# A change to a kernel

A Trainium2 kernel in Tile. Each change is traced through the code before it is run; then its result is given, and at the end why.

## The inputs

From the reference program:

~~~python
D_MODEL = 1024
BATCH = 1
SEQ = 256
DEPTH = 2
CHUNK = 64
N_A = DEPTH // 2
N_B = DEPTH - N_A
RET_HEADS = 4
RET_QK_DIM = D_MODEL // RET_HEADS
RET_V_DIM = 2 * D_MODEL // RET_HEADS
ROPE_BASE = 10000.0
FOX_HEADS = 16
FOX_HEAD_DIM = D_MODEL // FOX_HEADS
Q_BLOCK = 128
FORGET_BIAS = 3.0
D_FF = 2816
N_EXPERTS = 8
TOP_K = 2
D_FF_EXPERT = 3584
N_DENSE = (DEPTH + 1) // 2
N_MOE = DEPTH // 2
EPS = 1e-6
kernel_name = "yoco_retention_fox_moe_trunk"
_drawn_inputs = setup_inputs
def setup_inputs(seed: int = 0) -> dict:
    key = jax.random.key(seed)
    ks = jax.random.split(key, 32)
    D = D_MODEL
    f32 = jnp.float32
    def nrm(k, shape):
        return jax.random.normal(k, shape, f32)
    def w(k, shape, fan_in, scale=1.0):
        return nrm(k, shape) * (scale * fan_in ** -0.5)
    return {
        "x": nrm(ks[0], (BATCH, SEQ, D)),
        "c": nrm(ks[1], (BATCH, D)),
        "ada_w": w(ks[2], (DEPTH, D, 6 * D), D, 0.5),
        "ada_b": 0.02 * nrm(ks[3], (DEPTH, 6 * D)),
        "norm_g": 1.0 + 0.01 * nrm(ks[4], (DEPTH, 2, D)),
        "ret_w_in": w(ks[5], (N_A, D, 6 * D), D),
        "ret_w_o": w(ks[6], (N_A, 2 * D, D), 2 * D),
        "kv_ada_w": w(ks[7], (D, 2 * D), D, 0.5),
        "kv_ada_b": 0.02 * nrm(ks[8], (2 * D,)),
        "kv_norm_g": 1.0 + 0.01 * nrm(ks[9], (D,)),
        "fox_w_kv": w(ks[10], (D, 2 * D), D),
        "fox_w_f": w(ks[11], (D, FOX_HEADS), D),
        "fox_b_f": FORGET_BIAS + 0.1 * nrm(ks[12], (FOX_HEADS,)),
        "fox_w_qg": w(ks[13], (N_B, D, 2 * D), D),
        "fox_w_o": w(ks[14], (N_B, D, D), D),
        "ffn_w_gate": w(ks[15], (N_DENSE, D, D_FF), D),
        "ffn_w_up": w(ks[16], (N_DENSE, D, D_FF), D),
        "ffn_w_down": w(ks[17], (N_DENSE, D_FF, D), D_FF),
        "router_w": w(ks[18], (N_MOE, D, N_EXPERTS), D),
        "router_b": 0.01 * nrm(ks[19], (N_MOE, N_EXPERTS)),
        "moe_w_gate": w(ks[20], (N_MOE, N_EXPERTS, D, D_FF_EXPERT), D),
        "moe_w_up": w(ks[21], (N_MOE, N_EXPERTS, D, D_FF_EXPERT), D),
        "moe_w_down": w(ks[22], (N_MOE, N_EXPERTS, D_FF_EXPERT, D), D_FF_EXPERT),
        "final_ada_w": w(ks[23], (D, 2 * D), D, 0.5),
        "final_ada_b": 0.02 * nrm(ks[24], (2 * D,)),
        "final_norm_g": 1.0 + 0.01 * nrm(ks[25], (D,)),
    }
def setup_inputs(seed=0):
    import zlib
    import numpy as np
    out = dict(_drawn_inputs(seed))
    spreads = {}
    factors = {'norm_g': 4.051,
     'kv_ada_b': 7.619,
     'kv_norm_g': 8.0,
     'fox_w_f': 3.667,
     'fox_b_f': 8.0,
     'router_b': 4.41,
     'final_norm_g': 34.59,
     'final_ada_b': 2.995}
    for name, (base, spread) in spreads.items():
        noise = np.random.default_rng([zlib.crc32(name.encode()), seed]).standard_normal(out[name].shape)
        drawn = base * np.exp(spread * noise) if base else spread * noise
        out[name] = __import__('jax').numpy.asarray(drawn.astype(out[name].dtype))
    for name, factor in factors.items():
        out[name] = (out[name] * factor).astype(out[name].dtype)
    return out
~~~

## The kernel

This version passes the check below. Parts that the changes do not touch are left out, as marked.

~~~python
from contextlib import ExitStack
from functools import partial
import numpy as np
import concourse.bass as bass
import concourse.tile as tile
from concourse import mybir
from concourse._compat import with_exitstack
F32 = mybir.dt.float32
F32R = mybir.dt.float32r
I32 = mybir.dt.int32
AF = mybir.ActivationFunctionType
OP = mybir.AluOpType
AX = mybir.AxisListType
PSUM = bass.MemoryType.PSUM
D, S, KT, TT = 1024, 256, 8, 2
EPS = 1e-6
RH, CHUNK = 4, 64
FH = 16
DFF, NE, DFE = 2816, 8, 3584
NEG = -1e30
def constants():
    f = np.float32
# ... lines 23 to 41 left out
def trunk(ctx: ExitStack, tc: tile.TileContext, x, c, ada_w, ada_b, norm_g, ret_w_in, ret_w_o,
# ... lines 43 to 46 left out
    mm, vec, act = nc.tensor.matmul, nc.vector, nc.scalar
    def pool(name, bufs=1, **kw):
        return tc.tile_pool(name=name, bufs=bufs, reuse_waits="tile", **kw)
    keep = ctx.enter_context(pool("keep"))
    ps = ctx.enter_context(pool("ps", space=PSUM))
    wp = ctx.enter_context(pool("wp"))
    BANKS = {"mm": 4, "at": 4}
    def bank(shape, name="pm", tag="mm"):
        return ps.tile(shape, F32, tag=tag, bufs=BANKS[tag], name=name)
    def row_bcast(src, offset, n):
        return bass.AP(tensor=src.tensor, offset=src.offset + offset, ap=[[0, 128], [1, n]])
    def rearr(src, offset, pitch, kt, n):
        return bass.AP(tensor=src.tensor, offset=src.offset + offset,
                       ap=[[pitch, 128], [128 * pitch, kt], [1, n]])
    class Ring:
        def __init__(self, tag, dtype, n):
            self.tag, self.dtype, self.n = tag, dtype, 0
            self.base, self.more, self.phase = [(wp, n)], [], None
        def extend(self, p, n, phase):
            self.more, self.phase, self.n = [(p, n)], phase, 0
        def size(self, phase):
            return sum(k for _, k in self.slots(phase))
        def slots(self, phase):
            return (self.more if phase is not None and phase == self.phase else []) + self.base
        def tile(self, shape, phase=None):
            slots = self.slots(phase)
            i = self.n % sum(k for _, k in slots)
            self.n += 1
            for p, k in slots:
                if i < k:
                    return p.tile(shape, self.dtype, tag=self.tag, bufs=k, name=self.tag)
                i -= k
    NR, NW = 4, 6
    rawr, hir, lor = Ring("raw", F32, NR), Ring("whi", F32R, NW), Ring("wlo", F32R, NW)
    class Stream:
        def __init__(self):
            self.items, self.loaded, self.used, self.h = [], 0, 0, 0
            self.raws, self.made, self.spare = {}, [], 2
        def load(self, upto):
            while self.loaded < min(upto, len(self.items)):
                it = self.items[self.loaded]
                raw = rawr.tile(it["shape"], it.get("phase"))
                nc.sync.dma_start(raw, it["src"])
                self.raws[self.loaded] = raw
                self.loaded += 1
        def step(self, later):
# ... lines 93 to 107 left out
            hi = hir.tile(hs, it["phase"])
            act.copy(hi, part)
            lo = lor.tile(hs, it["phase"])
# ... lines 111 to 115 left out
        def done(self):
            del self.raws[self.used]
            self.used += 1
        def fill(self, spare, steps):
            later = []
            while self.used < len(self.items) and steps > 0:
                it = self.items[self.used]
                if "use" not in it and len(self.made) >= hir.size(it["phase"]) - spare:
                    break
                self.step(later)
                steps -= 1
            return later
        def half(self, steps=3):
            while not self.made:
                self.start()
            w = self.made.pop(0)
            later = self.fill(self.spare, steps)
            tick()
            for f in later:
                f()
            return w
        def start(self):
            later = []
            self.step(later)
            for f in later:
                f()
    stream = Stream()
    side, queue = [], []
    def tick():
        for g in side[::-1]:
            if next(g, "end") == "end":
                side.remove(g)
        if queue:
            g = queue.pop(0)
            if next(g, "end") != "end":
                side.append(g)
    def flush():
        while side or queue:
            tick()
    def split(hi, lo, src):
        act.copy(hi, src)
        vec.tensor_tensor(lo, src, hi.bitcast(F32), op=OP.subtract)
# ... lines 158 to 164 left out
    crow = xp.tile([8, 128], F32, name="crow")
    nc.sync.dma_start(crow, c.rearrange("b (k p) -> (b k) p", p=128))
    cm = keep.tile([128, 904], F32, name="cm")
    nc.sync.dma_start(cm[:, :256], misc[:, :256])
    ident, ones, tri, stri, iota = (cm[:, i * 128:(i + 1) * 128] for i in range(5))
    fmask, prio = cm[:, 640:896], cm[:, 896:904]
    xt = xp.tile([128, TT, D], F32, name="xt")
    nc.sync.dma_start(xt, x.rearrange("b (t p) d -> p (b t) d", p=128))
    invd = keep.tile([128, 1], F32, name="invd")
    vec.memset(invd, 1.0 / D)
    epsc = keep.tile([128, 1], F32, name="epsc")
    vec.memset(epsc, EPS)
    csil = keep.tile([128, KT], F32, name="csil")
    vcol = keep.tile([128, 152], F32, name="vcol")
    ng = lambda i: vcol[:, 112 + i * 8:120 + i * 8]
    kvg = vcol[:, 144:152]
    hT = np1.tile([128, KT, S], F32, name="hT")
    wf = keep.tile([128, KT, FH], F32, name="wf")
    bf = keep.tile([128, FH], F32, name="bf")
    rw = keep.tile([128, KT, NE], F32, name="rw")
    rb_ = keep.tile([NE, 1], F32, name="rb_")
    cols, rowp, early_rows = {}, [], []
    def ada_add(acc, raw, kt, kt0=0):
        if kt == kt0:
            vec.tensor_scalar(acc, raw[:, kt % 2, :], csil[:, kt:kt + 1], None, op0=OP.mult)
        else:
            vec.scalar_tensor_tensor(acc, raw[:, kt % 2, :], csil[:, kt:kt + 1], acc, op0=OP.mult, op1=OP.add)
    def ada_acc():
        return np1.tile([128, D], F32, tag="adaacc", bufs=4, name="adaacc")
    def ada_col(acc, key, bias):
# ... lines 195 to 199 left out
        t = keep.tile([128, 8], F32, name=f"ada_{key}")
# ... lines 201 to 204 left out
        vec.tensor_tensor(t, t, bias, op=OP.add)
        cols[key] = t
    def ada_row(acc, key, off, plus, times):
        t = keep.tile([128, D], F32, name=key)
        off_t = rowp[0].tile([128, D], F32, tag="rowb", name="rowb")
# ... lines 210 to 217 left out
        if times is not None:
            g = rowp[0].tile([128, D], F32, tag="rowb", name="rowg")
# ... lines 220 to 225 left out
    def col_sum(m, block, v, start, stop):
        if start and m % 4 == 0:
            pcs.append(bank([128, 4], name="pc", tag="at"))
        mm(pcs[m // 4][:, m % 4:m % 4 + 1], block, v, start=start and m % 4 == 0, stop=stop, skip_group_check=True)
    def first_items(name):
        src, off, pitch, _ = ada_src(0, name)
        acc = first[name] = ada_acc()
        on_pe = (0, 2) if name == "sh1" else ()
        def use(raw, kt):
            if kt in on_pe:
                for m in range(8):
                    col_sum(m, raw[:, kt % 2, m * 128:(m + 1) * 128], csil[:, kt:kt + 1], kt == on_pe[0], False)
                return
            if name == "sc1" or kt < KT - 2:
                ada_add(acc, raw, kt, 1 if 0 in on_pe else 0)
                return
            sl = slice(kt % 2 * 512, kt % 2 * 512 + 512)
            for k in range(2):
                vec.scalar_tensor_tensor(acc[:, sl], raw[:, k, sl], csil[:, KT - 2 + k:KT - 1 + k], acc[:, sl],
                                         op0=OP.mult, op1=OP.add)
        return [dict(src=rearr(src, off + s * 256 * pitch, pitch, 2, D), shape=[128, 2, D],
                     use=lambda raw, k, s=s: use(raw, 2 * s + k)) for s in range(4)]
    ADA = ("sh1", "sc1", "g1", "sh2", "sc2", "g2")
    def ada_src(l, name):
        i = ADA.index(name)
        return ada_w, l * D * 6 * D + i * D, 6 * D, vcol[:, l * 48 + i * 8:l * 48 + i * 8 + 8]
    kept = []
    def gap():
        if kept:
            g = kept.pop(0)
            next(g)
            next(g)
            queue.append(g)
            queue.extend(kept)
            kept.clear()
    def ada_items(src, offset, pitch, finish, keep_back=False, rows=False):
# ... lines 262 to 267 left out
                def late():
                    yield
                    yield
                    yield from finish(hold["acc"])
# ... lines 272 to 279 left out
    def ada_cols(l, name, keep_back=False):
        src, off, pitch, bias = ada_src(l, name)
        return ada_items(src, off, pitch, lambda acc: ada_col(acc, f"{name}_{l}", bias), keep_back)
    def kv_cols(i, key, keep_back=False):
        return ada_items(kv_ada_w, i * D, 2 * D,
                         lambda acc: ada_col(acc, key, vcol[:, 96 + i * 8:104 + i * 8]), keep_back)
    def rows(src, off, pitch, key, bias, plus, times):
        return ada_items(src, off, pitch, lambda acc: ada_row(acc, key, bias, plus, times), rows=True)
    def gain(key, g, name):
        t = keep.tile([128, KT], F32, name=name)
        vec.scalar_tensor_tensor(t, cols[key], 1.0, g, op0=OP.add, op1=OP.mult)
        return t
    K8, K4, K2 = ([128, KT, 256], "n"), ([128, 4, 512], "k"), ([128, 2, D], "n")
    def want(src, offset, pitch, kind, phase=None):
        shape, by = kind
        return [dict(src=rearr(src, offset, pitch, shape[1], shape[2]), shape=shape, by=by, phase=phase)]
    def want4(src, offset, pitch, phase=None):
        return sum((want(src, offset + hf * 512 * pitch, pitch, K4, phase) for hf in range(2)), [])
    def mixed(weights, others, lo, hi):
        res, done = [], 0
        for i, w in enumerate(weights):
            res.append(w)
            upto = min(len(others), max(0, -(-len(others) * (i + 1 - lo) // max(1, hi - lo))))
            res += others[done:upto]
            done = max(done, upto)
        return res + others[done:]
    NJ, EJ = DFF // 256, DFE // 512
# ... lines 307 to 346 left out
    def rsqrt(p, v, shape, name):
        iv = p.tile(shape, I32, name=name + "i", tag="rs_i", bufs=2)
        y = p.tile(shape, F32, name=name + "y", tag="rs_y", bufs=2)
        t = p.tile(shape, F32, name=name + "t", tag="rs_t", bufs=2)
        vec.tensor_scalar(iv, v.bitcast(I32), 1, None, op0=OP.logical_shift_right)
        vec.tensor_scalar(iv, iv, -1.0, 1597463007.0, op0=OP.mult, op1=OP.add)
        g = iv.bitcast(F32)
        for _ in range(3):
# ... lines 355 to 359 left out
    def newton(r, u, v):
        vec.reciprocal(r, v)
        vec.tensor_tensor(u, u, r, op=OP.mult)
        vec.tensor_tensor(u, u, r, op=OP.mult)
        vec.scalar_tensor_tensor(r, u, 1.5, r, op0=OP.add, op1=OP.mult)
    class Norm:
        def __init__(self, p):
            self.p, self.sq, self.n = p, [], 0
            self.st = bank([128, TT], name="st", tag="at")
            self.v = p.tile([128, TT], F32, name="nv")
        def square(self, kt):
            if kt == 0:
                act.activation(self.v[:, 0:1], epsc, AF.Sqrt)
            sq = self.p.tile([128, S], F32, tag="mt", bufs=8, name="sq")
            act.activation(sq, hT[:, kt, :], AF.Square)
            self.sq.append(sq)
        def sum(self, upto=KT):
            while self.n < min(upto, len(self.sq)):
                for t in range(TT):
                    mm(self.st[:, t:t + 1], self.sq[self.n][:, t * 128:(t + 1) * 128], invd,
                       start=(self.n == 0 and t == 0), stop=(self.n == KT - 1), skip_group_check=True)
                self.n += 1
        def finish(self, fillers=(gap, gap)):
# ... lines 383 to 387 left out
            r = p.tile([128, TT], F32, name="nr")
            u = p.tile([128, TT], F32, name="nu")
            vec.tensor_scalar(u, self.st, EPS, -0.5, op0=OP.add, op1=OP.mult)
            newton(r, u, v)
            dg = p.tile([128, TT, 128], F32, name="dg")
# ... lines 393 to 397 left out
        def modulate(self, g, sh, hi, lo=None):
            ts = []
            for kt in range(KT):
                t = self.p.tile([128, S], F32, tag="mt", bufs=8, name="mt")
# ... lines 402 to 411 left out
    def run(gen):
        for _ in gen:
            pass
    PASSES = ((0, 0), (1, 0), (0, 1))
    def proj_b(dst, xs, first=False):
        if first:
            w = [stream.half(), stream.half()]
# ... lines 419 to 430 left out
    def proj_a(dsts, w, xs, kt0, nk, first, last):
        for t, dst in enumerate(dsts):
            for k in range(nk):
                for i, (a, b) in enumerate(PASSES):
                    mm(dst, xs[b][:, kt0 + k, t * 128:t * 128 + 128], w[a][:, k, :],
                       start=(first and k == 0 and i == 0), stop=(last and k == nk - 1 and i == 2))
    def proj_a4(dsts, xs):
        for i in range(4):
            proj_a(dsts, stream.half(), xs, i * 2, 2, i == 0, i == 3)
# ... lines 440 to 455 left out
    def accs():
        return [bank([128, 2, S], name=f"acc{i}") for i in range(4)]
    vrow = xp.tile([128, 2, 128], F32, name="vrow")
# ... lines 459 to 467 left out
    for kt in range(0, KT, 2):
        px = bank([128, 2, S], name="px")
# ... lines 470 to 477 left out
    for _ in range(4):
# ... lines 479 to 484 left out
    for _ in range(5):
# ... lines 486 to 490 left out
    for _ in range(4):
# ... lines 492 to 494 left out
    with ExitStack() as st:
        rp = st.enter_context(rpool("rp"))
        ah = rp.tile([128, KT, S], F32R, name="ah")
        al = rp.tile([128, KT, S], F32R, name="al")
        sh = keep.tile([128, KT], F32, name="ada_sh1_0")
# ... lines 500 to 513 left out
        rot = rp.tile([128, 2, S], F32, name="rot")
# ... lines 515 to 517 left out
        def rotary(name, first=False):
            pq = bank([128, 2, S], name="pq")
            proj_b(pq, xs, first)
            t1 = rp.tile([128, 2, S], F32, tag="rt1", name="rt1")
            t2 = rp.tile([128, 2, S], F32, tag="rt2", name="rt2")
            q = rp.tile([128, 2, S], F32, tag=name, bufs=2, name=name)
            vec.tensor_tensor(t1, pq, rot[:, None, 0, :].to_broadcast([128, 2, S]), op=OP.mult)
            vec.tensor_tensor(t2, pq, rot[:, None, 1, :].to_broadcast([128, 2, S]), op=OP.mult)
            vec.tensor_tensor(q[:, 0, :], t1[:, 0, :], t2[:, 1, :], op=OP.subtract)
            vec.tensor_tensor(q[:, 1, :], t1[:, 1, :], t2[:, 0, :], op=OP.add)
            return q
        def token_major(name, fn):
            dst = [bank([128, 512], name="pa") for _ in range(TT)]
            proj_a4(dst, xs)
            o = rp.tile([128, TT, 512], F32, tag=name, bufs=2, name=name)
            for t in range(TT):
                act.activation(o[:, t, :], dst[t], fn)
            return o
        def mix(h, q, k, v, sg, dec):
# ... lines 537 to 541 left out
            sd = rp.tile([128, 384], F32, tag="sd", bufs=1, name="sd")
# ... lines 543 to 549 left out
            mv = rp.tile([128, TT, 2], F32, tag="mv", bufs=2, name="mv")
            for t in range(TT):
                bs = rp.tile([128, 6], F32, tag="bs", bufs=2, name="bs")
                vec.bn_stats(bs, po[t])
                vec.bn_aggr(mv[:, t, :], bs)
            var = rp.tile([128, TT], F32, tag="var", bufs=2, name="var")
# ... lines 556 to 564 left out
            zh = rp.tile([128, 4, S], F32R, tag="zh", bufs=3, name="zh")
            zl = rp.tile([128, 4, S], F32R, tag="zl", bufs=3, name="zl")
# ... lines 567 to 575 left out
        for h in range(RH):
# ... lines 577 to 582 left out
            dec = rp.tile([128, 384], F32, tag="dec", bufs=2, name="dec")
# ... lines 584 to 598 left out
    with ExitStack() as st:
        fp = st.enter_context(rpool("fp"))
        mh = fp.tile([128, KT, S], F32R, name="mh")
        ml = fp.tile([128, KT, S], F32R, name="ml")
# ... lines 603 to 606 left out
        for j in range(NJ + 1):
            if j < NJ:
                pg = bank([128, 2, S], name="pg", tag="at")
                proj_b(pg, xs, j == 0)
                hd = fp.tile([128, 2, S], F32, tag="hd", bufs=2, name="hd")
# ... lines 612 to 615 left out
                hh = fp.tile([128, 2, S], F32R, tag="hh", bufs=2, name="hh")
                hl = fp.tile([128, 2, S], F32R, tag="hl", bufs=2, name="hl")
# ... lines 618 to 626 left out
    with ExitStack() as st:
        xp2 = st.enter_context(rpool("xp2"))
        kh = xp2.tile([128, KT, S], F32R, tag="kh", name="kh")
        kl = xp2.tile([128, KT, S], F32R, tag="kl", name="kl")
        qh = xp2.tile([128, KT, S], F32R, name="qh")
        ql = xp2.tile([128, KT, S], F32R, name="ql")
# ... lines 633 to 638 left out
        Ft = xp2.tile(S3, F32, name="Ft")
        Fh = xp2.tile([FH, 384], F32R, name="Fh")
        Fl = xp2.tile([FH, 384], F32R, name="Fl")
        nsel = xp2.tile([FH, FH], F32R, name="nsel")
        wfh = xp2.tile([128, KT, FH], F32R, name="wfh")
        wfl = xp2.tile([128, KT, FH], F32R, name="wfl")
        def forget():
# ... lines 646 to 650 left out
            fT = xp2.tile([128, S], F32, tag="fz2", bufs=2, name="fT")[0:FH, :]
# ... lines 652 to 657 left out
            fz, fa, fe, fu, fl, fr = (xp2.tile(S3, F32, name=n) for n in ("fz", "fa", "fe", "fu", "fl", "fr"))
# ... lines 659 to 677 left out
            yield
            pF = bank(S3, name="pF", tag="at")
            mm(pF[:, 0, :], tri, fz[:, 0, :], start=True, stop=True)
            mm(pF[:, 1, :], ones, fz[:, 0, :], start=True, stop=False)
# ... lines 682 to 684 left out
            yield
            pFT = bank([FH, 384], name="pFT", tag="at")
            for i, t in enumerate((0, 0, 1)):
                nc.tensor.transpose(pFT[:, i * 128:(i + 1) * 128], Ft[:, t, :], ident)
            split(Fh, Fl, pFT)
            yield
        def early():
            yield from norm.modulate(Gq, cols["sh1_1"], qh, ql)
        kT = xp2.tile([128, KT, S], F32, name="fkT")
        def keys(j):
            pk = bank([128, 2, S], name="pk")
            proj_b(pk, kv, j == 0)
            act.copy(kT[:, 2 * j:2 * j + 2, :], pk)
        def queries(j):
            pk = bank([128, 2, S], name="pk")
            proj_b(pk, xs)
            q = xp2.tile([128, 2, S], F32, tag="fqT", bufs=2, name="fqT")
            act.activation(q, pk, AF.Copy, scale=0.125)
            return q
        def inverse(sg):
            yield
            for n in range(4):
                part = sg[:, n * 128:(n + 1) * 128]
                vec.tensor_scalar(part, part, 1.0, None, op0=OP.add)
                vec.reciprocal(part, part)
                yield
        def out_gates(j):
            pk = bank([128, 2, S], name="pk")
            proj_b(pk, xs)
            sg = xp2.tile([128, 2, S], F32, tag="fsg", bufs=2, name="fsg")
            act.activation(sg, pk, AF.Exp, scale=-1.0)
            sgs[j] = sg
            side.append(inverse(sg.rearrange("p k n -> p (k n)")))
        def values(n):
            dst = [bank([128, 512], name="pv2") for _ in range(TT)]
            proj_a4(dst, kv)
            for t in range(TT):
                act.copy(vv[:, t, n * 512:(n + 1) * 512], dst[t])
        sgs, os_ = {}, {}
        def head(h, q):
# ... lines 725 to 727 left out
            sel = nsel[:, h:h + 1].to_broadcast([FH, 128])
            pS = bank([128, 384], name="pS", tag="at")
            mm(pS, sel, Fh, start=True, stop=False, skip_group_check=True)
            mm(pS, sel, Fl, start=False, stop=False, skip_group_check=True)
            for t, sl in enumerate((slice(0, 128), slice(128, 384))):
                mm(pS[:, sl], q[b0:b0 + 64, i, t * 128:t * 128 + 128], kT[b0:b0 + 64, kt, 0:t * 128 + 128],
                   start=False, stop=True, skip_group_check=True)
            dm = xp2.tile([128, 384], F32, tag="dm", bufs=4, name="dm")
# ... lines 736 to 739 left out
            mx = xp2.tile([128, 2], F32, tag="mx", bufs=4, name="mx")
            vec.tensor_reduce(mx[:, 0:1], dm[:, 0:128], axis=AX.X, op=OP.max, negate=True)
            vec.tensor_reduce(mx[:, 1:2], dm[:, 128:384], axis=AX.X, op=OP.max, negate=True)
            sm = xp2.tile([128, 2], F32, tag="sm", bufs=4, name="sm")
# ... lines 744 to 749 left out
            yield
            pT = bank([128, 384], name="pT", tag="at")
            for b in range(3):
                nc.tensor.transpose(pT[:, b * 128:(b + 1) * 128], dm[:, b * 128:(b + 1) * 128], ident)
            pts = xp2.tile([128, 384], F32, tag="pts", bufs=2, name="pts")
            act.copy(pts, pT)
            yield
            if h % 2 == 0:
                os_[h // 2] = bank([128, S], name="oT", tag="at")
            oT = os_[h // 2]
            vs = slice(h * 64, h * 64 + 64)
# ... lines 761 to 763 left out
            if h % 2:
                z = xp2.tile([128, S], F32, tag="fz2", bufs=2, name="fz2")
                vec.tensor_tensor(z, oT, sgs[j][:, i, :], op=OP.mult)
                act.copy(fzh[:, h // 2, :], z)
                yield
                vec.tensor_tensor(fzl[:, h // 2, :], z, fzh[:, h // 2, :].bitcast(F32), op=OP.subtract)
            yield
        side.append(early())
        keys(0)
        split(wfh, wfl, wf)
        keys(1)
        keys(2)
        side.append(forget())
        keys(3)
        vv = xp2.tile([128, TT, D], F32, name="vv")
        values(0)
        values(1)
        fzh = xp2.tile([128, KT, S], F32R, tag="kh", name="fzh")
        fzl = xp2.tile([128, KT, S], F32R, tag="kl", name="fzl")
# ... lines 783 to 787 left out
        for j in range(4):
# ... lines 789 to 791 left out
            out_acc(acc, (fzh[:, 2 * j:2 * j + 2, :], fzl[:, 2 * j:2 * j + 2, :]), 2, j == 0, j == 3,
                    cols.get("g1_1"), norm)
    mo = ctx.enter_context(rpool("mo"))
    wp2 = ctx.enter_context(rpool("wp2"))
    rawr.extend(wp2, 5, "moe")
    mth = mo.tile([128, TT, D], F32R, name="mth")
    mtl = mo.tile([128, TT, D], F32R, name="mtl")
    htok = mo.tile([128, TT, D], F32, name="htok")
    gates = mo.tile([128, TT, NE], F32, name="gates")
    posm = mo.tile([128, TT, NE], F32, name="posm")
    flag = mo.tile([128, 1], I32, name="flag")
    stream.load(stream.used + rawr.size("moe"))
    with ExitStack() as st:
        rt = st.enter_context(rpool("rt"))
        strir, onesr = (rt.tile([128, 128], F32R, name=n) for n in ("strir", "onesr"))
        act.copy(strir, stri)
        act.copy(onesr, ones)
        phts = []
        def turn_h(t):
            for n in range(2):
                pm = bank([128, 4, 128], name="pht")
                for k in range(4):
                    nc.tensor.transpose(pm[:, k, :], hT[:, n * 4 + k, t * 128:(t + 1) * 128], ident)
                phts.append((htok[:, t, n * 512:(n + 1) * 512], pm.rearrange("p k n -> p (k n)")))
        norm.finish([partial(turn_h, 0), partial(turn_h, 1)])
        for dst, src in phts[:2]:
            act.copy(dst, src)
        m32 = rt.tile([128, KT, S], F32, name="m32")
        run(norm.modulate(gain("sc2_1", ng(3), "G11"), cols["sh2_1"], m32))
        for dst, src in phts[2:]:
            act.copy(dst, src)
        pl = bank([NE, S], name="pl", tag="at")
        for kt in range(KT):
            mm(pl, rw[:, kt, :], m32[:, kt, :], start=(kt == 0), stop=(kt == KT - 1))
        for f in stream.fill(0, 1):
            f()
        lgT = rt.tile([NE, S], F32, name="lgT")
        act.activation(lgT, pl, AF.Identity, bias=rb_)
        pms = []
        for t in range(TT):
            for n in range(2):
# ... lines 833 to 835 left out
                pm = pm.rearrange("p k n -> p (k n)")
                sl = slice(n * 512, (n + 1) * 512)
                act.copy(mth[:, t, sl], pm)
                pms.append((mtl[:, t, sl], pm, mth[:, t, sl].bitcast(F32)))
        sh3 = [128, TT, NE]
        b8 = lambda a: a[:, :, None].to_broadcast(sh3)
        lg = bank(sh3, name="lg", tag="at")
        for t in range(TT):
            nc.tensor.transpose(lg[:, t, :], lgT[:, t * 128:(t + 1) * 128], ident[0:NE, 0:NE])
        prb = prio[:, None, :].to_broadcast(sh3)
        def top(src, name):
            m = mo.tile([128, TT], F32, name=name + "m")
            vec.tensor_reduce(m, src, axis=AX.X, op=OP.max)
            eq = rt.tile(sh3, F32, name=name + "e")
            vec.tensor_tensor(eq, src, b8(m), op=OP.is_equal)
            vec.tensor_tensor(eq, eq, prb, op=OP.mult)
            pm_ = rt.tile([128, TT], F32, name=name + "p")
            vec.tensor_reduce(pm_, eq, axis=AX.X, op=OP.max)
            oh = mo.tile(sh3, F32, name=name + "o")
            vec.tensor_tensor(oh, eq, b8(pm_), op=OP.is_equal)
            return m, oh
        m1, oh1 = top(lg, "t1")
        lg2 = rt.tile(sh3, F32, name="lg2")
        vec.scalar_tensor_tensor(lg2, oh1, -3e38, lg, op0=OP.mult, op1=OP.add)
        m2, oh2 = top(lg2, "t2")
        sel = rt.tile(sh3, F32R, name="sel")
        vec.tensor_tensor(sel, oh1, oh2, op=OP.add)
        for o, pm, hi in pms[:2]:
            vec.tensor_tensor(o, pm, hi, op=OP.subtract)
        pc = bank([128, 3, NE], name="pcum", tag="at")
        mm(pc[:, 0, :], strir, sel[:, 0, :], start=True, stop=True)
        mm(pc[:, 1, :], onesr, sel[:, 0, :], start=True, stop=False)
        mm(pc[:, 1, :], strir, sel[:, 1, :], start=False, stop=True)
        mm(pc[:, 2, :], onesr, sel[:, 0, :], start=True, stop=False)
        mm(pc[:, 2, :], onesr, sel[:, 1, :], start=False, stop=True)
        vec.scalar_tensor_tensor(posm, pc[:, 0:2, :], 1.0, sel.bitcast(F32), op0=OP.add, op1=OP.mult)
        vec.tensor_scalar(posm, posm, -1.0, None, op0=OP.add)
        P0 = mo.tile([128, TT, 128], F32R, name="P0")
        for t in range(TT):
            vec.tensor_scalar(P0[:, t, :], iota, posm[:, t, 0:1], None, op0=OP.is_equal)
        for o, pm, hi in pms[2:]:
            vec.tensor_tensor(o, pm, hi, op=OP.subtract)
        for f in stream.fill(0, 4):
            f()
        cmax = rt.tile([128, 1], F32, name="cmax")
        vec.tensor_reduce(cmax, pc[:, 2, :], axis=AX.X, op=OP.max)
        vec.tensor_scalar(cmax, cmax, 128.0, None, op0=OP.is_gt)
        vec.tensor_copy(flag, cmax)
    def weigh():
        e2, g1 = (mo.tile([128, TT], F32, name=n) for n in ("e2", "g1"))
        vec.tensor_tensor(e2, m2, m1, op=OP.subtract)
        yield
        act.activation(e2, e2, AF.Exp)
        yield
        vec.tensor_scalar(g1, e2, 1.0, None, op0=OP.add)
        vec.reciprocal(g1, g1)
        vec.tensor_tensor(e2, e2, g1, op=OP.mult)
        t8 = mo.tile(sh3, F32, name="t8")
        vec.tensor_tensor(t8, oh2, b8(e2), op=OP.mult)
        vec.tensor_tensor(gates, oh1, b8(g1), op=OP.mult)
        vec.tensor_tensor(gates, gates, t8, op=OP.add)
        yield
    p1.close()
    g2row = cols["g2row"]
    with ExitStack() as st:
        ep = st.enter_context(pool("ep"))
        gh = ep.tile([128, TT, NE], F32R, name="gh")
        gl = ep.tile([128, TT, NE], F32R, name="gl")
        idr = ep.tile([128, 128], F32R, name="idr")
        act.copy(idr, ident)
        ex = {}
        def gather(e, P=None):
            if P is None:
                P = ep.tile([128, TT, 128], F32R, tag="P", bufs=1, name="P")
                for t in range(TT):
                    vec.tensor_scalar(P[:, t, :], iota, posm[:, t, e:e + 1], None, op0=OP.is_equal)
                yield
            xe = [ep.tile([128, KT, 128], F32R, tag=nm, bufs=2, name=nm) for nm in ("xeh", "xel")]
            ex[e] = d = {"x": xe}
            for i, (src, dst) in enumerate(zip((mth, mtl), xe)):
                for n in range(2):
                    px = bank([128, 4, 128], name="pxe", tag="at")
                    for k in range(4):
                        kt = n * 4 + k
                        for t in range(TT):
                            mm(px[:, k, :], src[:, t, kt * 128:(kt + 1) * 128], P[:, t, :],
                               start=(t == 0), stop=(t == 1))
                    act.copy(dst[:, n * 4:n * 4 + 4, :], px)
                    yield
            if e == 0:
                yield from weigh()
                split(gh, gl, gates)
                yield
            pPT = bank([128, S], name="pPT", tag="at")
            for t in range(TT):
                mm(pPT[:, t * 128:(t + 1) * 128], P[:, t, :], idr, start=True, stop=True)
            d["PT"] = ep.tile([128, S], F32R, tag="PT", bufs=2, name="PT")
            act.copy(d["PT"], pPT)
            yield
            pg = bank([128, 2, NE], name="pgs", tag="at")
            i = 0
            for t in range(TT):
                for g in (gh, gl):
                    mm(pg[:, 0, :], P[:, t, :], g[:, t, :], start=(i == 0), stop=(i == 3))
                    i += 1
            d["gs"] = ep.tile([128, 1], F32, tag="gs", bufs=2, name="gs")
            vec.tensor_copy(d["gs"], pg[:, 0, e:e + 1])
            yield
        def turn(e, j, hd, res):
            yield
            pT = bank([128, 4, 128], name="pTe", tag="at")
            for k in range(4):
                nc.tensor.transpose(pT[:, k, :], hd[:, k * 128:(k + 1) * 128], ident)
            hh = ep.tile([128, 4, 128], F32R, tag="ehh", bufs=2, name="ehh")
            hl = ep.tile([128, 4, 128], F32R, tag="ehl", bufs=2, name="ehl")
            split(hh, hl, pT)
            res += [hh, hl]
        yd = []
        def down(e, j, res):
            if j == 0:
                yd[:] = [bank([128, 512], name="yd", tag="at") for _ in range(2)]
            for hf in range(2):
                for n in range(2):
                    w = stream.half()
                    proj_a([yd[n]], w, res, hf * 2, 2, j == 0 and hf == 0, j == EJ - 1 and hf == 1)
            if j < EJ - 1:
                return
            yh = ep.tile([128, D], F32R, tag="yh", name="yh")
            yl = ep.tile([128, D], F32R, tag="yl", name="yl")
            ys = []
            for n in range(2):
                y = ep.tile([128, 512], F32, tag="y", bufs=2, name="y")
                vec.scalar_tensor_tensor(y, yd[n], ex[e]["gs"], g2row[:, n * 512:(n + 1) * 512],
                                         op0=OP.mult, op1=OP.mult)
                ys.append(y)
            for n, y in enumerate(ys):
                split(yh[:, n * 512:(n + 1) * 512], yl[:, n * 512:(n + 1) * 512], y)
            side.append(scatter(ex[e]["PT"], yh, yl))
        def scatter(PT, yh, yl):
            for n in range(2):
                sl = slice(n * 512, (n + 1) * 512)
                for t in range(TT):
                    yield
                    pz = bank([128, 512], name="psc", tag="at")
                    mm(pz, PT[:, t * 128:(t + 1) * 128], yh[:, sl], start=True, stop=False)
                    mm(pz, PT[:, t * 128:(t + 1) * 128], yl[:, sl], start=False, stop=True)
                    vec.tensor_tensor(htok[:, t, sl], htok[:, t, sl], pz, op=OP.add)
        g0 = gather(0, P0)
        for _ in range(4):
            next(g0)
        side.append(g0)
        todo = None
        for e in range(NE):
            for j in range(EJ):
                if j == EJ - 2 and e < NE - 1:
                    side.append(gather(e + 1))
                pgu = []
                last = e == NE - 1 and j == EJ - 1
                if last:
                    stream.spare = 5
                for _ in range(2):
                    pd = bank([128, 512], name="pgu")
                    proj_a4([pd], ex[e]["x"])
                    pgu.append(pd)
                    if len(pgu) == 1:
                        hd = ep.tile([128, 512], F32, tag="ehd", bufs=2, name="ehd")
# ... lines 1002 to 1004 left out
                if last:
                    side.append(turn(e, j, hd, res))
                if todo:
                    down(*todo)
                if not last:
                    side.append(turn(e, j, hd, res))
                todo = (e, j, res)
        flush()
# ... lines 1013 to 1016 left out
    with tc.If(rv > 0):
        overflow(tc, pool, bank, rawr, ident, iota, posm, gates, mth, mtl, htok, g2row, pick,
                 moe_w_gate, moe_w_up, moe_w_down)
    with ExitStack() as st:
        fn = st.enter_context(pool("fn"))
        ss, v, r, u = (fn.tile([128, TT], F32, name=n) for n in ("fss", "fv", "fr", "fu"))
        act.activation(v[:, 0:1], epsc, AF.Sqrt)
        os = []
        for t in range(TT):
            sq = fn.tile([128, D], F32, tag="fsq", bufs=2, name="fsq")
            act.activation(sq, htok[:, t, :], AF.Square, accum_out=ss[:, t:t + 1])
            o = fn.tile([128, D], F32, tag="fo", bufs=2, name="fo")
            vec.tensor_tensor(o, htok[:, t, :], cols["fscale"], op=OP.mult)
            os.append(o)
        act.activation(v, ss, AF.Sqrt, bias=epsc, scale=1.0 / D)
        vec.tensor_scalar(u, ss, -0.5 / D, -0.5 * EPS, op0=OP.mult, op1=OP.add)
        newton(r, u, v)
        for t, o in enumerate(os):
            for n in range(2):
                sl = slice(n * 512, (n + 1) * 512)
                vec.scalar_tensor_tensor(o[:, sl], o[:, sl], r[:, t:t + 1], cols["fshift"][:, sl],
                                         op0=OP.mult, op1=OP.add)
                nc.sync.dma_start(out[0, t * 128:(t + 1) * 128, sl], o[:, sl])
def overflow(tc, pool, bank, rawr, ident, iota, posm, gates, mth, mtl, htok, g2row, pick,
             moe_w_gate, moe_w_up, moe_w_down):
    nc = tc.nc
    mm, vec, act = nc.tensor.matmul, nc.vector, nc.scalar
    with ExitStack() as st:
        op = st.enter_context(pool("ov"))
        with tc.For_i(0, NE, 1) as e:
            pk = op.tile([128, NE], F32, name="o_pk")
            nc.sync.dma_start(pk, pick[bass.ds(e, 1), :, :].rearrange("o p e -> p (o e)"))
            pe = op.tile([128, TT], F32, name="o_pe")
            ge = op.tile([128, TT], F32, name="o_ge")
            sc = op.tile([128, TT, NE], F32, name="o_sc")
            for src, dst in ((posm, pe), (gates, ge)):
                vec.tensor_tensor(sc, src, pk[:, None, :].to_broadcast([128, TT, NE]), op=OP.mult)
                vec.tensor_reduce(dst, sc, axis=AX.X, op=OP.add)
            vec.tensor_scalar(pe, pe, -128.0, None, op0=OP.add)
            P = op.tile([128, TT, 128], F32, name="o_P")
            for t in range(TT):
                vec.tensor_scalar(P[:, t, :], iota, pe[:, t:t + 1], None, op0=OP.is_equal)
            pg = bank([128, 8], name="o_pg")
            for t in range(TT):
                mm(pg[:, 0:1], P[:, t, :], ge[:, t:t + 1], start=(t == 0), stop=(t == 1))
            gs = op.tile([128, 1], F32, name="o_gs")
            vec.tensor_copy(gs, pg[:, 0:1])
            PT = op.tile([128, S], F32, name="o_PT")
            pp = bank([128, S], name="o_pp")
            for t in range(TT):
                nc.tensor.transpose(pp[:, t * 128:(t + 1) * 128], P[:, t, :], ident)
            vec.tensor_copy(PT, pp)
            xe = op.tile([128, KT, 128], F32, name="o_xe")
            for n in range(2):
                px = bank([128, 4, 128], name="o_px")
                for k in range(4):
                    kt = n * 4 + k
                    i = 0
                    for t in range(TT):
                        for src in (mth, mtl):
                            mm(px[:, k, :], src[:, t, kt * 128:(kt + 1) * 128].bitcast(F32), P[:, t, :],
                               start=(i == 0), stop=(i == 3))
                            i += 1
                vec.tensor_copy(xe[:, n * 4:n * 4 + 4, :], px)
            y = op.tile([128, D], F32, name="o_y")
            vec.memset(y, 0.0)
            for j in range(DFE // 512):
                pgu = []
                for w_ in (moe_w_gate, moe_w_up):
                    pd = bank([128, 512], name="o_pd")
                    for hf in range(2):
                        w = rawr.tile([128, 4, 512])
# ... lines 1089 to 1091 left out
                        for k in range(4):
                            mm(pd, xe[:, hf * 4 + k, :], w[:, k, :], start=(hf == 0 and k == 0),
                               stop=(hf == 1 and k == 3))
                    pgu.append(pd)
                sg = op.tile([128, 512], F32, name="o_sg")
# ... lines 1097 to 1101 left out
                hT = op.tile([128, 4, 128], F32, name="o_hT")
                vec.tensor_copy(hT, pT)
                pd = [bank([128, 512], name="o_py") for _ in range(2)]
                for hf in range(2):
                    w = rawr.tile([128, 2, D])
                    nc.sync.dma_start(w, moe_w_down[0, bass.ds(e, 1), j * 512 + hf * 256:j * 512 + hf * 256 + 256, :]
                                      .rearrange("o (k p) n -> p (o k) n", p=128))
                    for n in range(2):
                        for k in range(2):
                            mm(pd[n], hT[:, hf * 2 + k, :], w[:, k, n * 512:(n + 1) * 512],
                               start=(hf == 0 and k == 0), stop=(hf == 1 and k == 1))
                for n in range(2):
                    sl = slice(n * 512, (n + 1) * 512)
# ... lines 1115 to 1122 left out
_INS = ["x", "c", "ada_w", "ada_b", "norm_g", "ret_w_in", "ret_w_o", "kv_ada_w", "kv_ada_b",
# ... lines 1124 to 1126 left out
def kernel(**inputs):
# ... lines 1128 to 1134 left out
    for name, a in data.items():
        a = np.ascontiguousarray(a)
        arrays[f"in_{name}_dram"] = a
        args.append(nc.dram_tensor(f"in_{name}_dram", a.shape, mybir.dt.from_np(a.dtype),
                                   kind="ExternalInput").ap())
    args.append(nc.dram_tensor("out_0_dram", (1, S, D), F32, kind="ExternalOutput").ap())
# ... lines 1141 to 1145 left out
~~~

## The check

Each version is built for the chip and then run in the instruction-level simulator with its race detector on. The run must end, and the outputs must be finite and agree with the reference within bounds. A version can fail by a data race, a semaphore race, a deadlock, NaN or inf, wrong values, a read of memory that it has not written, or a refusal by the build. The simulator fills memory that was never written with NaN and refuses most reads of bytes that still belong to an earlier tile. Tile gives a tile its slot at its first write; tiles of one tag take their slots in the order in which the code first writes them, while other ready work may be reordered; a deadlock over slots is found when the kernel is built. The race detector takes semaphore waits and drains, with what follows from them, as order. Queue order serves between TensorE's matmuls and transposes, except in the row-tile case below; on another engine it does not order a compute instruction's write after an earlier compute instruction's read, whatever the distance. It also counts as data races, when nothing orders them, two engines on one PSUM bank and 32-partition quadrant, reads included; two matmuls from different row tiles of one tiling mode into one bank and quadrant; and two Pool instructions in which different Q7 cores both read or both write the same 16 partitions, the cores being counted from each operand's start partition. A wait on an engine's compute instruction covers its earlier compute instructions. Most reads of SBUF or PSUM bytes last written under another tensor's name are refused, padding included.

## Change 1, to the kernel above

~~~diff
--- before.py
+++ after.py
@@ -793,7 +793,7 @@
                     cols.get("g1_1"), norm)
     mo = ctx.enter_context(rpool("mo"))
     wp2 = ctx.enter_context(rpool("wp2"))
-    rawr.extend(wp2, 5, "moe")
+    rawr.extend(wp2, 4, "moe")
     mth = mo.tile([128, TT, D], F32R, name="mth")
     mtl = mo.tile([128, TT, D], F32R, name="mtl")
     htok = mo.tile([128, TT, D], F32, name="htok")
@@ -870,9 +870,10 @@
         mm(pc[:, 2, :], onesr, sel[:, 1, :], start=False, stop=True)
         vec.scalar_tensor_tensor(posm, pc[:, 0:2, :], 1.0, sel.bitcast(F32), op0=OP.add, op1=OP.mult)
         vec.tensor_scalar(posm, posm, -1.0, None, op0=OP.add)
-        P0 = mo.tile([128, TT, 128], F32R, name="P0")
-        for t in range(TT):
-            vec.tensor_scalar(P0[:, t, :], iota, posm[:, t, 0:1], None, op0=OP.is_equal)
+        P0 = mo.tile([128, TT, 2, 128], F32R, name="P0")
+        for i in range(2):
+            for t in range(TT):
+                vec.tensor_scalar(P0[:, t, i, :], iota, posm[:, t, i:i + 1], None, op0=OP.is_equal)
         for o, pm, hi in pms[2:]:
             vec.tensor_tensor(o, pm, hi, op=OP.subtract)
         for f in stream.fill(0, 4):
@@ -899,48 +900,40 @@
     g2row = cols["g2row"]
     with ExitStack() as st:
         ep = st.enter_context(pool("ep"))
-        gh = ep.tile([128, TT, NE], F32R, name="gh")
-        gl = ep.tile([128, TT, NE], F32R, name="gl")
         idr = ep.tile([128, 128], F32R, name="idr")
         act.copy(idr, ident)
         ex = {}
         def gather(e, P=None):
+            pair = (e, e + 1)
             if P is None:
-                P = ep.tile([128, TT, 128], F32R, tag="P", bufs=1, name="P")
-                for t in range(TT):
-                    vec.tensor_scalar(P[:, t, :], iota, posm[:, t, e:e + 1], None, op0=OP.is_equal)
+                P = ep.tile([128, TT, 2, 128], F32R, tag="P", bufs=1, name="P")
+                for i in range(2):
+                    for t in range(TT):
+                        vec.tensor_scalar(P[:, t, i, :], iota, posm[:, t, e + i:e + i + 1], None, op0=OP.is_equal)
                 yield
-            xe = [ep.tile([128, KT, 128], F32R, tag=nm, bufs=2, name=nm) for nm in ("xeh", "xel")]
-            ex[e] = d = {"x": xe}
-            for i, (src, dst) in enumerate(zip((mth, mtl), xe)):
-                for n in range(2):
-                    px = bank([128, 4, 128], name="pxe", tag="at")
-                    for k in range(4):
-                        kt = n * 4 + k
+            xes = [[ep.tile([128, KT, 128], F32R, tag=nm, bufs=3, name=nm) for nm in ("xeh", "xel")] for _ in pair]
+            for i in range(2):
+                ex[e + i] = {"x": xes[i]}
+            for hl, src in enumerate((mth, mtl)):
+                for n in range(4):
+                    px = bank([128, 2, 2, 128], name="pxe", tag="at")
+                    for k in range(2):
+                        kt = n * 2 + k
                         for t in range(TT):
-                            mm(px[:, k, :], src[:, t, kt * 128:(kt + 1) * 128], P[:, t, :],
+                            mm(px[:, k], src[:, t, kt * 128:(kt + 1) * 128], P[:, t],
                                start=(t == 0), stop=(t == 1))
-                    act.copy(dst[:, n * 4:n * 4 + 4, :], px)
+                    for i in range(2):
+                        act.copy(xes[i][hl][:, n * 2:n * 2 + 2, :], px[:, :, i, :])
                     yield
             if e == 0:
                 yield from weigh()
-                split(gh, gl, gates)
+            for i in range(2):
+                pPT = bank([128, S], name="pPT", tag="at")
+                for t in range(TT):
+                    mm(pPT[:, t * 128:(t + 1) * 128], P[:, t, i, :], idr, start=True, stop=True)
+                PT = ex[e + i]["PT"] = ep.tile([128, S], F32R, tag="PT", bufs=3, name="PT")
+                act.copy(PT, pPT)
                 yield
-            pPT = bank([128, S], name="pPT", tag="at")
-            for t in range(TT):
-                mm(pPT[:, t * 128:(t + 1) * 128], P[:, t, :], idr, start=True, stop=True)
-            d["PT"] = ep.tile([128, S], F32R, tag="PT", bufs=2, name="PT")
-            act.copy(d["PT"], pPT)
-            yield
-            pg = bank([128, 2, NE], name="pgs", tag="at")
-            i = 0
-            for t in range(TT):
-                for g in (gh, gl):
-                    mm(pg[:, 0, :], P[:, t, :], g[:, t, :], start=(i == 0), stop=(i == 3))
-                    i += 1
-            d["gs"] = ep.tile([128, 1], F32, tag="gs", bufs=2, name="gs")
-            vec.tensor_copy(d["gs"], pg[:, 0, e:e + 1])
-            yield
         def turn(e, j, hd, res):
             yield
             pT = bank([128, 4, 128], name="pTe", tag="at")
@@ -964,14 +957,15 @@
             yl = ep.tile([128, D], F32R, tag="yl", name="yl")
             ys = []
             for n in range(2):
-                y = ep.tile([128, 512], F32, tag="y", bufs=2, name="y")
-                vec.scalar_tensor_tensor(y, yd[n], ex[e]["gs"], g2row[:, n * 512:(n + 1) * 512],
-                                         op0=OP.mult, op1=OP.mult)
+                y = ep.tile([128, 512], F32, tag="y", bufs=1, name="y")
+                vec.tensor_tensor(y, yd[n], g2row[:, n * 512:(n + 1) * 512], op=OP.mult)
                 ys.append(y)
             for n, y in enumerate(ys):
                 split(yh[:, n * 512:(n + 1) * 512], yl[:, n * 512:(n + 1) * 512], y)
-            side.append(scatter(ex[e]["PT"], yh, yl))
-        def scatter(PT, yh, yl):
+            side.append(scatter(e, yh, yl))
+        def scatter(e, yh, yl):
+            PT = ex[e]["PT"]
+            yield
             for n in range(2):
                 sl = slice(n * 512, (n + 1) * 512)
                 for t in range(TT):
@@ -979,15 +973,16 @@
                     pz = bank([128, 512], name="psc", tag="at")
                     mm(pz, PT[:, t * 128:(t + 1) * 128], yh[:, sl], start=True, stop=False)
                     mm(pz, PT[:, t * 128:(t + 1) * 128], yl[:, sl], start=False, stop=True)
-                    vec.tensor_tensor(htok[:, t, sl], htok[:, t, sl], pz, op=OP.add)
+                    vec.scalar_tensor_tensor(htok[:, t, sl], pz, gates[:, t, e:e + 1], htok[:, t, sl],
+                                             op0=OP.mult, op1=OP.add)
         g0 = gather(0, P0)
-        for _ in range(4):
+        for _ in range(8):
             next(g0)
         side.append(g0)
         todo = None
         for e in range(NE):
             for j in range(EJ):
-                if j == EJ - 2 and e < NE - 1:
+                if j == EJ - 3 and e % 2 and e < NE - 1:
                     side.append(gather(e + 1))
                 pgu = []
                 last = e == NE - 1 and j == EJ - 1
~~~

### Trace

1. The hunks, in order.
 - `rawr.extend(wp2, 4, "moe")`: ring "raw" in wp2 goes from 5 to 4 slots.
 - `P0` in `mo` becomes [128, TT, 2, 128], filled for experts 0 and 1.
 - `gh` and `gl` go. `gather` serves a pair: `P` doubles, `xeh`/`xel` go to 3 bufs, `px` is [128, 2, 2, 128], `PT` goes to 3 bufs, and the `pgs` bank and `gs` go.
 - `down`: `y` has bufs=1 and loses the `gs` factor.
 - `scatter(e, yh, yl)` takes `PT` from `ex`, yields once more, and scales by `gates[:, t, e:e + 1]`.
 - `g0` is advanced 8 times; later gathers start at `j == EJ - 3 and e % 2`.

2. Raw ring. Does any printed line need 9 slots? `size("moe")` is now 4 + 4 = 8, and `stream.load(stream.used + rawr.size("moe"))` follows it. `extend` sets `self.n = 0`, so the next four loads go to wp2, the following four to base, then wp2 again. Slots are reused in consumption order as long as the items in flight when it extends sit in base, which holds four. `overflow` calls `rawr.tile` without a phase and so gets base only, as before. `step` is left out; its lookahead is not printed. No printed constant 9 remains.

3. P0. Writes are `P0[:, t, i, :]` for (i, t) = (0,0), (0,1), (1,0), (1,1), each from `posm[:, t, i:i + 1]`, a [128, 1] fp32 scalar. All four blocks of 128 are written before `gather(0, P0)`. An fp32r output of an `is_equal` existed already, and VectorE works SBUF to SBUF here. Its only printed reader is `gather`.

4. The pair's matmul. `px[:, k]` is [128, 2, 128], 256 fp32; k = 0, 1 fill 512 fp32 = 2048 bytes, one bank. Moving `P[:, t]` is [128, 256], contiguous; stationary `src[:, t, kt*128:...]` is 128 by 128; both are F32R. Does k=1's start destroy k=0? The Trainium skill's PSUM page says that a first matmul clears the bits over the bank but not the data. k=0 has already had t=1 when k=1 starts, so its sum is final. n = 0..3 gives kt = 0..7, with copies to `n * 2:n * 2 + 2`: 0:2, 2:4, 4:6, 6:8. `px[:, :, i, :]` is [128, 2, 128], matching the destination. Both ACT copies read a bank that PE has finished with; Tile puts the wait there.

5. Is everything of `xe` written before expert 0 reads it? With P given there is no leading yield, and there are 2 × 4 yields after copies. Eight `next` calls end at the eighth, after hi and lo are complete for experts 0 and 1. The rest of g0 (weigh, PT) runs on ticks.

6. Slots of `xeh`, 3 bufs. Pair 0,1 takes two. gather(2) starts at e=1, j=4 (EJ = 7): one tile takes the third slot, the other that of expert 0, whose last gate and up matmuls were issued at e=0, j=6. Experts 1, 2, 3 then hold all three. gather(4) at e=3, j=4: experts 1 and 2 are finished, 3 is live, so two slots are free. gather(6) at e=5 is alike. No reader of a wanted slot lies after the writer. A gather has 1 + 8 + 2 yields; each j issues 8 halves plus 4 in `down`, so ticks suffice before the next expert begins two j later.

7. `PT`, 3 bufs. PT0's reader, scatter(0), is appended in `down` at e=1, j=0 and needs six ticks or so, against 12 per j. gather(2) writes PT2 and PT3 at e=1, j≥4, when PT0 is free. PT1 is read at e=2 and keeps its slot. `P`, bufs=1: gather(4) writes it two experts after gather(2)'s last `pPT`.

8. `y` with bufs=1: do the two tiles deadlock? Code order is write y0, write y1, split y0, split y1. y1's first write needs y0's slot, which is freed by y0's split, printed later. A strict code order would lock. However, slots are taken at first write in tag order (y0, y1), and other ready work may be scheduled meanwhile where no engine's order is fixed. By its data, split(y0) needs only y0 and the `yh`/`yl` slot, whose previous readers, the scatter of the previous expert, were issued almost an expert ago. Nothing in it depends on y1. So y0, split y0, y1, split y1 is available, and there is no cycle. `yd[1]` stays held a little longer; the next `yd` pair is first written only afterwards, and two "at" banks remain for the others.

9. Gating moved to the scatter: is the value the same? Before, each slot was scaled by its token's gate; now `pz` row = token, times `gates[token, e]`. Unselected tokens have posm = (..)·0 − 1 = −1, which no iota value matches, so pz is 0 there. Positions of 128 and more are left to `overflow`, which still takes `gates` itself. The arithmetic agrees to rounding.

10. Legality of the new op: `scalar_tensor_tensor(htok, pz, gates[:, t, e:e+1], htok)` has one PSUM tensor, one SBUF tensor and an SBUF pointer scalar at partition 0. The PSUM page's limit of one PSUM tensor input is kept. `gates` is written by `weigh` in g0, a few ticks into e=0, before the first scatter at e=1. `y` reads `yd` and `g2row`: one PSUM input again.

11. The extra yield in `scatter`: `PT = ex[e]["PT"]` is read at the first `next`; `ex[e]` is never replaced. `flush` loops until `side` is empty, so one more yield is harmless. The lines after the loop are left out.

12. Space. Changes: wp2 −8192, P0 +1024, P +1024, xe +8192, PT +1024, y −2048, gh/gl/gs about −150: net near +900 bytes. Printed total while `ep` is open, with small tiles estimated: keep about 18050 (three 4096 rows included); wp 32768 + 49152 if a half is 4096 bytes; mo about 27100; wp2 32768; ep 512 + 24576 + 2048 + 3072 + 8192 + 8192 + 2048 + 4096 = 52736. Sum about 212,570, against about 212,800. That is roughly 250 bytes to spare. Lines 1002 to 1004 and parts of keep are left out, so the figure is not exact. In the route phase wp2 is 8 KiB smaller while P0 grows by 1 KiB, so it is easier there.

13. Weighing. Gather indices, slots, gating and operand rules all close. The riskiest new access is the write of the second `y` into a single slot; it is closed by the split of the first y being ready on its own. The remaining doubt is the narrow SBUF total, which the printed sizes fit, and after that the scheduler's handling of `y`. The forecast is a pass.

Verdict before the run: it passes the check (chance of passing: 77 in 100).

### Result

The version deadlocked.

~~~text
DeadlockException: Deadlock detected!
Tile y_7948 (needed by I-7949, InstTensorTensor from kernel.py::961) is waiting for a slot of tag 'y' (without tag= or offset=, a tile's tag is its name) of pool 'ep' (bufs=1); all of that tag's slots are held by y_7946.
Tile raw_7986 (needed by I-7987, InstDMACopy from kernel.py::89) is waiting for a slot of tag 'raw' (without tag= or offset=, a tile's tag is its name) of pool 'wp' (bufs=4); all of that tag's slots are held by raw_7776, raw_7799, raw_7830, raw_7855.
If the tiles on a line above must be live at the same time, raise bufs= for their tag or give some of them another tag.
  line 1136, in kernel: with _tile.TileContext(nc) as tc:
~~~

## Trying a fix

I-7949 is the `vec.tensor_tensor(y, ...)` of `down`; it writes y_7948, the second `y`, while y_7946, the first, holds the only slot. The change cut `y` from bufs=2 to 1 but left both writes before either `split`. y_7946 is freed only after its copy and its VectorE subtract, both printed after I-7949. Step 8 saw that order and trusted reordering; the run shows that the split was not taken ahead of the blocked write. The raw_7986 line, with its four holders in `wp`, is likely a consequence: weight splitting also needs VectorE. With one slot for both, the repair must put the last read of each `y` before the next write. Moving `split` into the first loop does so; a second buffer would cost 2048 bytes, against about 250 estimated spare.

~~~diff
--- before.py
+++ after.py
@@ -956,10 +956,7 @@
             yh = ep.tile([128, D], F32R, tag="yh", name="yh")
             yl = ep.tile([128, D], F32R, tag="yl", name="yl")
-            ys = []
             for n in range(2):
                 y = ep.tile([128, 512], F32, tag="y", bufs=1, name="y")
                 vec.tensor_tensor(y, yd[n], g2row[:, n * 512:(n + 1) * 512], op=OP.mult)
-                ys.append(y)
-            for n, y in enumerate(ys):
                 split(yh[:, n * 512:(n + 1) * 512], yl[:, n * 512:(n + 1) * 512], y)
             side.append(scatter(e, yh, yl))
~~~

Each `y` is now written, split and released before the next one is first written, so one slot serves in code order. Values and space stay as they were. `yd[1]` is held through the first split, but the next `yd` pair comes only in a later `down`. A hidden second fault could lie in the three `xeh`, `xel` and `PT` slots or the raw ring; their printed readers precede the reusing writes, so a pass is likely. Chance of passing: 88 in 100.

The patched version passed the check.

The run confirms that splitting each `y` before the next write cures the deadlock; the patched version was not run on a chip. The second write waits for the first split, as the single slot of the change already required; everything that the change set out to do stays. "weight splitting also needs VectorE" rests partly on left-out lines 111 to 115 and is a guess. With room, bufs=2 was another place to mend.

## Why change 1 failed

The deciding rule comes from the message itself: tiles that must be live at the same time need their own slots, as the two `y` must here, where `tc.manual_schedule()` makes each engine issue in code order. In code order, a list filled by one loop and read by a later one makes its tiles live together. Before the change, `bufs=2` gave each tile in `ys` its own slot, so neither write waited for a split of the same call.

On a chip. The build stops while the instructions are being ordered, so no program exists and nothing reaches a chip.

The trace in hindsight. Step 8 went wrong. It found the exact place and even wrote "A strict code order would lock", then closed it with "So y0, split y0, y1, split y1 is available, and there is no cycle."

That other ready work may be reordered was taken to hold here, though `tc.manual_schedule()`, in a left-out line, keeps every engine in its written order. Step 13 repeated the closure. The patched version writes the needed order into the code.

Step 12's total rests on estimates. The patched version keeps every size of the change and passed, so the space does fit, though the exact margin is not shown. Step 2's account of the ring agrees with the result, since the patched version keeps four slots in `wp2`. Step 6 miscounts at its end: a gather that starts at `j == EJ - 3` has three `j`, not two, before the next expert begins, which does not change its conclusion.

To carry over. When a change lowers `bufs` for a tag, count the tiles that the code first writes before the last use of the earliest one. If `tc.manual_schedule()` fixes the order, and a loop collects them in a list and a later loop reads them, allow one slot for each, or move the last use into the first loop, rather than count on the scheduler to interleave the loops.
